# A change to a kernel

A Trainium2 kernel in raw Bass. Each change is traced through the code before it is run; then its result is given, and at the end why.

## The inputs

From the reference program:

~~~python
D_MODEL = 1024
BATCH = 1
SEQ = 1024
DEPTH = 1
DEC_BATCH = 8
DEC_SEQ = 16
PAST_LEN = 512
CHUNK = 64
Q_BLOCK = 128
N_HEADS = 8
QK_NOPE = 64
QK_ROPE = 32
V_HEAD = 64
Q_LORA = 256
KV_LORA = 128
ROPE_THETA = 10000.0
MLA_SCALE = (QK_NOPE + QK_ROPE) ** -0.5
CONV_WIDTH = 512
CONV_K = 3
MIX_WIDTH = N_HEADS * V_HEAD + CONV_WIDTH
IN_WIDTH = Q_LORA + KV_LORA + QK_ROPE + 3 * CONV_WIDTH
SPLITS = [Q_LORA, Q_LORA + KV_LORA, Q_LORA + KV_LORA + QK_ROPE,
          Q_LORA + KV_LORA + QK_ROPE + CONV_WIDTH, Q_LORA + KV_LORA + QK_ROPE + 2 * CONV_WIDTH]
N_MEM = 256
X_HEADS = 4
X_HEAD_DIM = D_MODEL // X_HEADS
X_SCALE = X_HEAD_DIM ** -0.5
N_GROUPS = 4
EXPERTS_PER_GROUP = 8
N_EXPERTS = N_GROUPS * EXPERTS_PER_GROUP
TOP_K = 2
D_EXPERT = 512
MOE_BLOCK = 128
ALPHA = (2 * DEPTH) ** 0.25
BETA = (8 * DEPTH) ** -0.25
LN_EPS = 1e-5
RMS_EPS = 1e-6
kernel_name = "hybrid_mla_shortconv_hiermoe_stream_step"
~~~

The reference program's inputs, by name, type and shape:

~~~text
x_prompt: float32 [1, 1024, 1024]
x_sample: float32 [8, 16, 1024]
cache_kv_latent: float32 [1, 8, 512, 128]
cache_k_rope: float32 [1, 8, 512, 32]
cache_conv: float32 [1, 8, 2, 512]
cache_mem_k: float32 [1, 8, 256, 4, 256]
cache_mem_v: float32 [1, 8, 256, 4, 256]
mem_prompt: float32 [1, 256, 1024]
w_in: float32 [1, 1024, 1952]
q_norm_g: float32 [1, 256]
kv_norm_g: float32 [1, 128]
w_uq: float32 [1, 256, 768]
w_ukv: float32 [1, 128, 1024]
conv_w: float32 [1, 3, 512]
w_out: float32 [1, 1024, 1024]
ln1_g: float32 [1, 1024]
ln1_b: float32 [1, 1024]
w_xq: float32 [1, 1024, 1024]
w_xk: float32 [1, 1024, 1024]
w_xv: float32 [1, 1024, 1024]
w_xo: float32 [1, 1024, 1024]
ln2_g: float32 [1, 1024]
ln2_b: float32 [1, 1024]
w_router_group: float32 [1, 1024, 4]
b_router_group: float32 [1, 4]
w_router_expert: float32 [1, 1024, 32]
b_router_expert: float32 [1, 4, 8]
w_exp_gate: float32 [1, 32, 1024, 512]
w_exp_up: float32 [1, 32, 1024, 512]
w_exp_down: float32 [1, 32, 512, 1024]
ln3_g: float32 [1, 1024]
ln3_b: float32 [1, 1024]
~~~

## The kernel

This version passes the check below. Parts that the changes do not touch are left out, as marked.

~~~python
import concourse.bass as bass
from concourse import mybir
from contextlib import ExitStack, contextmanager
def consts_table():
    import numpy as np
    p = np.arange(128)
    ident = np.eye(128, dtype=np.float32)
    tri = (p[:, None] < p[None, :]).astype(np.float32)
    ones = np.ones((128, 128), np.float32)
    half = 16
    inv = (np.float32(10000.0) ** (-np.arange(half, dtype=np.float32) / np.float32(half))).astype(np.float32)
    rope = np.zeros((128, 9, 64), np.float32)
# ... lines 13 to 17 left out
    iota = np.broadcast_to(p.astype(np.float32), (128, 128))
    slot = 2 * (128 * np.arange(9)[None, :, None] + p[:, None, None]) + np.arange(2)[None, None, :] + 1
    return np.ascontiguousarray(np.concatenate(
        [ident, tri, ones, rope.reshape(128, -1), iota, slot.reshape(128, -1).astype(np.float32)], 1), np.float32)
class Count:
    def __init__(self, name):
        self.name, self.fixed, self.local, self.turn = name, 0, 0, None
    def next(self, by=1):
        self.local += by
        return by
    def value(self):
        own = self.fixed + self.local
        return own if self.turn is None else own + self.turn[0] * self.turn[1]
# ... lines 31 to 36 left out
def encoder_layer_kernel(nc, A, O):
    f32, f32r, i32, u32 = mybir.dt.float32, mybir.dt.float32r, mybir.dt.int32, mybir.dt.uint32
    ALU, ACT, AX = mybir.AluOpType, mybir.ActivationFunctionType, mybir.AxisListType
    ds = bass.ds
    P, D, NT, PT = 128, 1024, 9, 8
    NB, ROWS, PAST = 8, 16, 512
    H, DN, DR, DV = 8, 64, 32, 64
# ... lines 44 to 46 left out
    XH, XD, MEM = 4, 256, 256
    NG, EG, NE, FE = 4, 8, 32, 512
    KT = D // P
# ... lines 50 to 88 left out
    with ctx:
        def sb(name, shape, dt=f32):
            return ctx.enter_context(nc.sbuf_tensor(name, shape, dt))[tuple(slice(None) for _ in shape)]
# ... lines 92 to 94 left out
        ident, tri, ones = (tables[:, i * P:(i + 1) * P] for i in range(3))
        rope = tables[:, 3 * P:3 * P + NT * 64].rearrange("p (t c) -> p t c", t=NT)
        iota = tables[:, 3 * P + NT * 64:4 * P + NT * 64]
        slot_id = tables[:, 4 * P + NT * 64:].rearrange("p (t k) -> p t k", k=2)
        with nc.sbuf_tensor("x_high0", [P, D], f32r) as first:
            x_high = [first[:, :]]
        conv_w = sb("conv_w_rows", [P, 3, CW])
        w_router = sb("w_router", [P, KT, NG + NE])
        b_router = sb("b_router", [P, NG + NE])
        logits = sb("logits", [P, NT, NG + NE])
        gates = sb("gates", [P, 2, NT])
        minus_half = sb("minus_half", [P, 2])
        shift_by = [sb(f"shift_by{u}", [P, 1]) for u in (0, 1)]
        zero_row = sb("zero_row", [2, CW])
        with nc.sbuf_tensor("x_high1", [P, D], f32r) as second:
# ... lines 110 to 117 left out
        moments = [sb(f"moments{u}", [P, 2]) for u in (0, 1)]
        rstd = [sb(f"rstd{u}", [P, 1]) for u in (0, 1)]
        xmax = [sb(f"xmax{u}", [P, XH]) for u in (0, 1)]
        xsum = [sb(f"xsum{u}", [P, XH]) for u in (0, 1)]
# ... lines 122 to 124 left out
        r_rank, r_expert, more_rank = (sb(n, [P, 2, NT]) for n in ("route_rank", "route_expert", "more_rank"))
        more_expert, more_from, more_sum = (sb(n, [P, 2 * NT]) for n in ("more_expert", "more_from", "more_sum"))
        ARENA, ROUNDED = 47872, 30720
        with nc.sbuf_tensor("arena", [P, ARENA], f32) as whole:
            arena = whole[:, :]
        with nc.sbuf_tensor("below", [P, 24576], f32) as lower:
            below = lower[:, :]
        LOWS = 39168 + 3 * D, 39168 + 7552
        x_low = []
        with nc.sbuf_tensor("below_lows", [P, LOWS[0]], f32), nc.sbuf_tensor("x_low0", [P, D], f32r) as first, \
                nc.sbuf_tensor("between_lows", [P, LOWS[1] - LOWS[0] - D], f32), nc.sbuf_tensor("x_low1", [P, D], f32r) as second:
            x_low += [first[:, :], second[:, :]]
# ... lines 137 to 162 left out
        VAL = ATT + 4096
        value = area(VAL, PT, H * DV)
# ... lines 165 to 167 left out
        def high(c):
            return rounded[:, c * 2 * D:c * 2 * D + D]
        def low(c):
            return rounded[:, c * 2 * D + D:(c + 1) * 2 * D]
# ... lines 172 to 195 left out
        wo_raw = [(ring[k % 4], *((3, 80) if k < 4 else (k - 4, (128, 48, 48, 96)[k - 4]))) for k in range(KT)]
# ... lines 197 to 216 left out
        xg, yo = ([beside[:, at + u * D:at + (u + 1) * D] for u in (0, 1)] for at in (4 * D, 6 * D))
# ... lines 218 to 220 left out
        def route(*dims):
            size = 1
            for d in dims:
                size *= d
            got, names = beside[:, at[0] - ROUNDED:at[0] - ROUNDED + size], "abc"[:len(dims)]
            at[0] += size
            return got if len(dims) == 1 else got.rearrange(f"p ({' '.join(names)}) -> p {' '.join(names)}",
                                                            **{c: d for c, d in zip(names, dims)})
        r_hot, r_prod, r_all = route(2, NT, NE), route(2, NT, NE), route(NT, NE)
        r_all = r_all.rearrange("p t (g e) -> p t g e", g=NG)
        picks = route(NT * NE)
        r_s4, r_group, r_gd, r_eg = (route(NT, NG) for _ in range(4))
# ... lines 233 to 239 stand in the diff
        r_cmp, r_cmp2 = r_prod.rearrange("p k t e -> p (k t e)")[:, 0:NE * NT].rearrange("p (e t) -> p e t", t=NT), \
            r_prod.rearrange("p k t e -> p (k t) e")
        sel_slot = rounded[:, 26624:26624 + 2 * PT * P].rearrange("p (k t c) -> p k t c", k=2, t=PT)
        sel_blk = rounded[:, 28672:28672 + 2 * NT * NE].rearrange("p (k t e) -> p k t e", k=2, t=NT)
# ... lines 244 to 253 left out
        T = [ctx.enter_context(nc.psum_tensor(f"T{u}", [P, 1024], f32)) for u in (0, 1)]
        M = [ctx.enter_context(nc.psum_tensor(f"M{u}", [P, 1024], f32)) for u in (0, 1)]
# ... lines 256 to 258 left out
        dve_step, pool_step = sem("dve_step"), sem("pool_step")
# ... lines 260 to 265 left out
        w_high, w_low, xT_low = (sem(n) for n in ("w_high", "w_low", "xT_low"))
# ... lines 267 to 283 left out
        ring_in = [sem(f"ring_in{r}") for r in range(4)]
        w_used = sem("w_used")
        rowsT_ps, rows_high, rows_low, o_low, product_ps = (sem(n) for n in ("rowsT_ps", "rows_high", "rows_low", "o_low", "product_ps"))
        sum_done, var_ready, rstd_ready, norm_ready, logits_done = (
            sem(n) for n in ("sum_done", "var_ready", "rstd_ready", "norm_ready", "logits_done"))
# ... lines 289 to 296 left out
        rank_ps, sel_ready, map_ps, plan_ready, routes_ready, more_step = (
            sem(n) for n in ("rank_ps", "sel_ready", "map_ps", "plan_ready", "routes_ready", "more_step"))
# ... lines 299 to 317 left out
        def in_turn(tiles, first, second):
            for n, tile in enumerate(tiles):
                first(*tile)
# ... lines 321 to 324 left out
        def _(sp):
# ... lines 326 to 332 left out
            for q in range(4):
                sp.dma_start(w_xk[:, 2 * q:2 * q + 2, :], by_rows("w_xk")[:, 2 * q:2 * q + 2, :]).then_inc(ring_in[q], 16)
# ... lines 335 to 343 left out
            for dst, src in ((q_gain, A["q_norm_g"]), (kv_gain, A["kv_norm_g"]), (b_router[:, 0:NG], A["b_router_group"]),
                             (b_router[:, NG:], A["b_router_expert"].rearrange("l g e -> l (g e)"))):
                sp.dma_start(dst, src.to_broadcast([P, dst.shape[1]])).then_inc(consts_in, 16)
            sp.dma_start(w_router[:, :, 0:NG], by_rows("w_router_group")).then_inc(consts_in, 16)
            sp.dma_start(w_router[:, :, NG:], by_rows("w_router_expert")).then_inc(consts_in, 16)
# ... lines 349 to 351 left out
            for k in (6, 7):
                sp.wait_ge(w_low, k - 5)
# ... lines 354 to 395 left out
            sp.dma_start(shift2, A["ln2_b"].to_broadcast([P, D])).then_inc(consts_in, 16)
            for k in range(3):
                sp.dma_start(conv_w[:, k, :], A["conv_w"][0, k:k + 1, :].to_broadcast([P, CW])).then_inc(consts_in, 16)
# ... lines 399 to 445 left out
            for dst, name in ((gain1, "ln1_g"), (shift1, "ln1_b")):
                sp.dma_start(dst, A[name].to_broadcast([P, D])).then_inc(ln_in, 16)
            load_conv(2)
            load_x(1)
            for k in range(6):
                sp.dma_start(wq_raw[k][0], w_xq_rows[:, k, :]).then_inc(ring_in[wq_raw[k][1]], 16)
# ... lines 452 to 463 left out
            for k in (6, 7):
                sp.wait_ge(w_low, 2 * KT + k - 5)
                sp.dma_start(wq_raw[k][0], w_xq_rows[:, k, :]).then_inc(ring_in[wq_raw[k][1]], 16)
            store_x1(PT - 1)
            sp.wait_ge(rows_low, NT)
            sp.dma_start(gain2, A["ln2_g"].to_broadcast([P, D])).then_inc(ln_in, 16)
# ... lines 470 to 472 left out
            sp.wait_ge(w_low, 3 * KT)
            for k in range(4):
                sp.dma_start(wo_raw[k][0], w_xo_rows[:, k, :]).then_inc(ring_in[wo_raw[k][1]], 16)
# ... lines 476 to 478 left out
            for k in range(4, KT):
                sp.wait_ge(w_low, 3 * KT + k - 3)
                sp.dma_start(wo_raw[k][0], w_xo_rows[:, k, :]).then_inc(ring_in[wo_raw[k][1]], 16)
# ... lines 482 to 544 left out
            sp.dma_start(gain3, A["ln3_g"].to_broadcast([P, D])).then_inc(ln_in, 16)
            sp.dma_start(shift3, A["ln3_b"].to_broadcast([P, D])).then_inc(ln_in, 16)
# ... lines 547 to 561 left out
        def _(pe):
# ... lines 563 to 581 left out
            for k in range(KT):
                if k % 2 == 0:
                    pe.wait_ge(ring_in[k // 2], 16)
# ... lines 585 to 599 left out
            def project(tiles):
# ... lines 601 to 607 left out
                for t, u, n in tiles:
                    pe.wait_ge(w_low, KT)
# ... lines 610 to 755 left out
            def chunks(rows):
# ... lines 757 to 769 left out
            for t in range(NT):
# ... lines 771 to 775 left out
                if t == 0:
                    pe.wait_ge(w_low, 2 * KT)
                if t > 1:
                    pe.wait_ge(sum_done, t - 1)
                for k in range(KT):
                    got = three_products(M[u], chunks(rows_hi[u]), chunks(rows_lo[u]), k)
                    if t == PT:
                        got.then_inc(w_used, 1)
# ... lines 784 to 789 left out
            def queries(j):
                pe.wait_ge(rows_high, NT + 2 * j + 2)
                pe.wait_ge(rows_low, NT + 2 * j + 2)
                for h in range(XH):
                    for c in (0, 1):
                        d = 2 * h + c
                        out = T[h // 2][:, (h % 2) * 512 + c * 256:(h % 2) * 512 + (c + 1) * 256]
                        for k in range(KT):
                            nc.tensor.matmul(out, high(k)[:, d * P:(d + 1) * P], x1T_hi[:, k, :], start=(k == 0), stop=False)
                            nc.tensor.matmul(out, high(k)[:, d * P:(d + 1) * P], x1T_lo[:, k, :], start=False, stop=False)
                            got = nc.tensor.matmul(out, low(k)[:, d * P:(d + 1) * P], x1T_hi[:, k, :], start=False, stop=(k == KT - 1))
# ... lines 801 to 827 left out
            pe.wait_ge(w_low, 3 * KT)
            queries(0)
            for j in range(PT // 2):
# ... lines 831 to 843 left out
                else:
# ... lines 845 to 847 left out
                    for k in range(KT):
                        three_products(T[1], hi, lo, k).then_inc(w_used, 1)
# ... lines 850 to 890 left out
            def outward(t, ks):
                u = t % 2
                for k in ks:
# ... lines 894 to 900 left out
                    if t == 0:
                        pe.wait_ge(w_low, 3 * KT + k + 1)
                    got = three_products(M[u], chunks(rows_hi[u]), chunks(rows_lo[u]), k)
                    if t == PT:
                        got.then_inc(w_used, 1)
# ... lines 906 to 913 left out
            def route_rows(t):
                pe.wait_ge(x2T_ready, t + 1)
                for k in range(KT):
                    got = nc.tensor.matmul(M[t % 2][:, 0:NG + NE], x2T[:, k, :], w_router[:, k, :], start=(k == 0), stop=(k == KT - 1))
# ... lines 918 to 938 left out
            weigh_memory_rows(NB - 1)
            turn_x2(PT - 1)
            turn_memory_rows(NB - 1)
# ... lines 942 to 956 stand in the diff
                    nc.tensor.matmul(M[1][:, 0:NE], sel_slot[:, k, t, :], sel_blk[:, k, t, :], start=(k == 0 and t == 0), stop=False)
            pe.wait_ge(softmax_in, 6)
            nc.tensor.matmul(ranks_last, tri, picks[:, PT * NE:], start=False, stop=True).then_inc(rank_ps, 1)
            pe.wait_ge(sel_ready, 2)
# ... lines 961 to 969 stand in the diff
                return got
            def gate_up(b, u, ks):
                for k in ks:
# ... lines 973 to 1007 left out
            def turn_rows(b, u, uses):
# ... lines 1009 to 1012 left out
                turn_strided(T[0], xg[u], KT).then_inc(xgT_ps, 1)
# ... lines 1014 to 1056 left out
        def _(act):
# ... lines 1058 to 1062 left out
            def split_gates(chunks):
                for k in chunks:
                    act.wait_ge(raw_in[2], 96 if k < 6 else 128)
                    nc.scalar.copy(high(k), w_stage[k]).then_inc(w_high, 1)
# ... lines 1067 to 1072 left out
            act.wait_ge(w_low, KT)
            act.wait_ge(mem_out, 32)
            def project(tiles):
# ... lines 1076 to 1079 left out
                for t, u, n in tiles:
                    act.wait_ge(latent_ps, t + 1)
                    nc.scalar.activation(cqn[u], M[u][:, 0:QL], ACT.Square, scale=float(QL) ** -0.5, accum_out=sumsq[u][:, 0:1])
                    nc.scalar.activation(sq_junk[:, u * KL:(u + 1) * KL], M[u][:, QL:QL + KL], ACT.Square, scale=float(KL) ** -0.5,
# ... lines 1084 to 1115 left out
            for c, src in enumerate((T[0], T[1], M[0], M[1])):
                act.wait_ge(value_ps, c + 1)
                nc.scalar.copy(value[:, 2 * c:2 * c + 2, :].rearrange("p i c -> p (i c)"), src[:, :]).then_inc(value_ready, 1)
# ... lines 1119 to 1145 left out
            for b in range(NB):
# ... lines 1147 to 1153 left out
                if b > 0:
                    act.wait_ge(w_low, KT + b - 1)
                nc.scalar.copy(high(b), w_out_raw[b]).then_inc(w_high, 1)
# ... lines 1157 to 1169 left out
            for k in range(KT):
                raw, slot, landed = wq_raw[k]
                act.wait_ge(ring_in[slot], landed)
                act.wait_ge(w_used, k + 1)
                nc.scalar.copy(high(k), raw).then_inc(w_high, 1)
            def turn_x1(t):
                act.wait_ge(rowsT_ps, NT + t + 1)
                nc.scalar.copy(x1T_hi[:, :, (t % 2) * P:(t % 2 + 1) * P], T[t % 2][:, :].rearrange("p (k c) -> p k c", k=KT)).then_inc(rows_high, 1)
            def queries(j):
                for h in range(XH):
# ... lines 1180 to 1185 stand in the diff
            queries(0)
            for j in range(PT // 2):
                if j < 3:
                    turn_x1(2 * j + 2)
# ... lines 1190 to 1192 left out
                for u in (0, 1):
                    act.wait_ge(negmax_ready, PT * H + 2 * j + u + 1)
                    for h in range(XH):
                        got = nc.scalar.activation(probs[u][:, h * MEM:(h + 1) * MEM], M[u][:, h * MEM:(h + 1) * MEM], ACT.Exp,
                                                   bias=xmax[u][:, h:h + 1], scale=1.0, accum_out=xsum[u][:, h:h + 1])
                    got.then_inc(exp_done, 1)
# ... lines 1199 to 1215 stand in the diff
                    act.wait_ge(norm_out[1], 16 * 4)
                for u in (0, 1):
                    got = nc.scalar.copy(oT[:, 2 * j + u, 0:4, :], M[0][:, :].rearrange("p (k u c) -> p k u c", k=4, u=2)[:, :, u, :])
                got.then_inc(oT_first, 1)
# ... lines 1220 to 1262 left out
            def split_gate_up(b, chunks):
                for c in chunks:
                    if c % 4 == 0:
                        act.wait_ge(raw_in[c // 4], 32 * b + 32)
                    if isinstance(b, int) and b == 0:
                        act.wait_ge(w_used, 2 * KT + c + 1)
                    else:
                        act.wait_ge(gu_used, 8 * b - 8 + c + 1)
                    nc.scalar.copy(high(c), w_raw[c // 4][:, c % 4, :]).then_inc(gu_high, 1)
            def split_down(b, chunks):
                for c in chunks:
                    if c == 0:
                        act.wait_ge(raw_in[2], 16 * b + 16 * KT + 16)
                    if isinstance(b, int) and b == 0:
                        act.wait_ge(w_used, 3 * KT)
                    else:
                        act.wait_ge(down_used, 4 * b - 4 + c + 1)
                    nc.scalar.copy(high(8 + c), w_raw[2][:, c, :]).then_inc(down_high, 1)
            def softmax(n, tiles):
                act.wait_ge(softmax_in, 3 * n + 1)
                nc.scalar.activation(r_eg[:, tiles, :], r_gd[:, tiles, :], ACT.Exp).then_inc(softmax_exp, 1)
                act.wait_ge(softmax_in, 3 * n + 2)
                nc.scalar.activation(r_e2[:, tiles], r_d2[:, tiles], ACT.Exp).then_inc(softmax_exp, 1)
            softmax(0, slice(0, PT))
# ... lines 1287 to 1292 stand in the diff
            def gathered_high(b, u):
                act.wait_ge(xgT_ps, b + 1)
                nc.scalar.copy(xT_parts[u][0], T[0][:, :]).then_inc(xgT_high, 1)
            def hidden_high(b, u):
# ... lines 1297 to 1304 left out
            for b in range(NE):
                u, coming = b % 2, b + 1 < NE
                if coming:
                    split_gate_up(b + 1, (0, 1))
                if b > 0:
                    hidden_high(b - 1, 1 - u)
                if coming:
                    split_gate_up(b + 1, (2, 3, 4))
                    gathered_high(b + 1, 1 - u)
                    split_gate_up(b + 1, (5, 6))
                silu(b, u)
                if coming:
                    split_gate_up(b + 1, (7,))
# ... lines 1318 to 1328 left out
            with act.Fori(0, MORE) as i:
                with act.If(i < more):
                    b = i + NE
                    split_gate_up(b, range(KT))
# ... lines 1333 to 1342 left out
            def square(p):
                u, t = p % 2, SEQ[p]
                act.wait_ge(logits_done, 2 + NT + p + 1)
                nc.scalar.activation(yk[t][:, 0, :], xl[t], ACT.Square, scale=1.0 / 32.0, bias=negmean[p % 3], accum_out=varsum[u]).then_inc(var_ready, 1)
            def normalise(p):
                u, t = p % 2, SEQ[p]
                act.wait_ge(norm_ready, NORMS + p + 1)
                nc.scalar.activation(xl[t], xl[t], ACT.Identity, scale=rstd[u][:, 0:1], bias=shift_by[u][:, 0:1]).then_inc(normed3, 1)
# ... lines 1351 to 1356 left out
        def _(dve):
            step = Count("dve")
# ... lines 1359 to 1365 left out
            def take_low(out, x, highs):
                return nc.vector.tensor_tensor(out, x, highs.bitcast(f32), ALU.subtract)
            def split_gates(chunks):
                for k in chunks:
                    dve.wait_ge(w_high, k + 1)
                    take_low(low(k), w_stage[k], high(k)).then_inc(w_low, 1)
# ... lines 1372 to 1378 left out
            def turn_rows(t, x, heads, rot):
                half = DR // 2
                cos = rope[:, ds(t, 1), 0:DR].to_broadcast([P, heads, DR])
                msin = rope[:, ds(t, 1), DR:DR + half].to_broadcast([P, heads, half])
                sin = rope[:, ds(t, 1), DR + half:].to_broadcast([P, heads, half])
# ... lines 1384 to 1386 left out
                nc.vector.tensor_tensor(b[:, :, half:], x[:, :, 0:half], sin, ALU.mult).then_inc(dve_step, step.next())
                dve.wait_ge(dve_step, step.value())
                return a, b
            def project(tiles):
                for t, u, n in tiles:
                    dve.wait_ge(xT_ready, 2 * t + 2)
                    take_low(x_low[u], T[u][:, :], x_high[u]).then_inc(xT_low, 1)
                for t, u, n in tiles:
# ... lines 1395 to 1399 left out
                    nc.vector.tensor_tensor(krpad[u][:, DN:].rearrange("p (h c) -> p h c", h=1), a, b, ALU.add).then_inc(norm_done, 1)
# ... lines 1401 to 1403 left out
                for t, u, n in tiles:
# ... lines 1405 to 1407 left out
                    nc.vector.tensor_tensor(x, a, b, ALU.add).then_inc(q_turned, 1)
            with dve.Fori(0, PT // 2) as j, step.loop(j, 4, PT // 2):
# ... lines 1410 to 1412 left out
            with dve.Fori(0, H // 2) as j, step.loop(j, 4 * PT, H // 2):
                for h, u, n in two(j):
                    dve.wait_ge(kT_ps, h + 3)
                    nc.vector.tensor_copy(kT[u][0:DN, :], M[1][0:DN, :]).then_inc(kT_ready, 1)
                    def row_max(n):
                        s, w = n % 2, (ORDER[n] + 1) * P
                        dve.wait_ge(s_ps, PT * h + n + 1)
                        nc.vector.memset(T[s][0:64, w - 64:w], FAR).then_inc(dve_step, step.next())
                        dve.wait_ge(dve_step, step.value())
                        nc.vector.tensor_reduce(negmax[s][:, 0:1], T[s][:, 0:w], AX.X, ALU.max, negate=True).then_inc(negmax_ready, 1)
# ... lines 1423 to 1429 left out
                    for n in range(PT):
# ... lines 1431 to 1434 left out
                        nc.vector.reciprocal(rinv[s][:, 0:1], rsum[s][:, 0:1]).then_inc(dve_step, step.next())
# ... lines 1436 to 1439 left out
                    dve.wait_ge(dve_step, step.value())
# ... lines 1441 to 1447 left out
            for b in range(NB):
                u = b % 2
                dve.wait_ge(sb_ps, b + 1)
                nc.vector.tensor_reduce(negmax[u][:, 0:1], M[u][:, 0:PAST + ROWS], AX.X, ALU.max, negate=True).then_inc(sb_negmax, 1)
                dve.wait_ge(sb_exp, b + 1)
                nc.vector.reciprocal(rinv[u][:, 0:1], rsum[u][:, 0:1]).then_inc(dve_step, step.next())
                dve.wait_ge(dve_step, step.value())
# ... lines 1455 to 1457 left out
                dve.wait_ge(w_high, KT + b + 1)
                take_low(low(b), w_out_raw[b], high(b)).then_inc(w_low, 1)
# ... lines 1460 to 1462 left out
            def add_rows(n, u, x, r):
                nc.vector.scalar_tensor_tensor(r[u], x[u], ALPHA, M[u][:, :], ALU.mult, ALU.add).then_inc(sum_done, 1)
                dve.wait_ge(sum_done, n + 1)
                nc.vector.bn_stats(stats[u][:, 0:6], r[u][:, 0:512])
                nc.vector.bn_stats(stats[u][:, 6:12], r[u][:, 512:]).then_inc(dve_step, step.next())
                dve.wait_ge(dve_step, step.value())
# ... lines 1469 to 1481 stand in the diff
                if t < PT:
                    take_low(rows_lo[u], T[u][:, :], rows_hi[u]).then_inc(rows_low, 1)
                else:
                    take_low(rows_lo[u][:, 0:512], mixTs.rearrange("p k c -> p (k c)"), rows_hi[u][:, 0:512])
                    take_low(rows_lo[u][:, 512:], T[u][:, 512:], rows_hi[u][:, 512:]).then_inc(rows_low, 1)
# ... lines 1487 to 1497 left out
            for k in range(KT):
                dve.wait_ge(w_high, 2 * KT + k + 1)
                take_low(low(k), wq_raw[k][0], high(k)).then_inc(w_low, 1)
            def turn_x1(t):
                dve.wait_ge(rows_high, NT + t + 1)
                at = slice((t % 2) * P, (t % 2 + 1) * P)
# ... lines 1504 to 1509 stand in the diff
            for j in range(PT // 2):
                if j < 3:
                    turn_x1(2 * j + 2)
# ... lines 1513 to 1515 left out
                for u in (0, 1):
                    dve.wait_ge(s_ps, PT * H + 2 * j + u + 1)
                    nc.vector.tensor_reduce(xmax[u][:, :], M[u][:, :].rearrange("p (h m) -> p h m", h=XH), AX.X, ALU.max,
                                            negate=True).then_inc(negmax_ready, 1)
                for u in (0, 1):
                    dve.wait_ge(exp_done, 2 + PT * H + 2 * j + u + 1)
                    nc.vector.reciprocal(xsum[u][:, :], xsum[u][:, :]).then_inc(dve_step, step.next())
                    dve.wait_ge(dve_step, step.value())
                    weights = probs[u].rearrange("p (h m) -> p h m", h=XH)
# ... lines 1525 to 1535 stand in the diff
                    dve.wait_ge(norm_out[1], 16 * 4)
                for u in (0, 1):
                    got = nc.vector.tensor_copy(oT[:, 2 * j + u, 4:8, :], M[1][:, :].rearrange("p (k u c) -> p k u c", k=4, u=2)[:, :, u, :])
                got.then_inc(oT_second, 1)
            nc.vector.memset(qx_b, 0.0).then_inc(dve_step, step.next())
            dve.wait_ge(dve_step, step.value())
            dve.wait_ge(qT_ready, H + 17 + 1)
            dve.wait_ge(ln_in, 48)
            def add_logits(t):
                dve.wait_ge(router_ps, t + 1)
                nc.vector.tensor_tensor(logits[:, t, :], M[t % 2][:, 0:NG + NE], b_router[:, :], ALU.add).then_inc(logits_done, 1)
            def then(ins):
                ins.then_inc(dve_step, step.next())
                dve.wait_ge(dve_step, step.value())
            def wide(x, *shape):
                return x.unsqueeze(len(x.shape)).to_broadcast([P, *shape])
            def first_largest(values, nt, n, best, first, scratch, pick):
                then(nc.vector.tensor_reduce(best, values, AX.X, ALU.max))
                then(nc.vector.tensor_tensor(scratch, values, wide(best, nt, n), ALU.is_equal))
                then(nc.vector.scalar_tensor_tensor(scratch, scratch, -64.0, iota[:, 0:n].unsqueeze(1).to_broadcast([P, nt, n]),
                                                    ALU.mult, ALU.add))
                then(nc.vector.tensor_reduce(first, scratch, AX.X, ALU.min))
# ... lines 1558 to 1574 stand in the diff
                                                  pick.unsqueeze(2).to_broadcast([P, nt, NG, EG]), wide(group, nt, NG, EG), ALU.mult)
                then(got)
                nc.vector.tensor_tensor(picks[:, tiles.start * NE:tiles.stop * NE].rearrange("p (t e) -> p t e", e=NE),
                                        r_hot[:, 0, tiles, :], r_hot[:, 1, tiles, :], ALU.add).then_inc(softmax_in, 1)
                for k in (0, 1):
                    nc.vector.tensor_tensor(sel_blk[:, k, tiles, :], r_hot[:, k, tiles, :],
                                            slot_id[:, tiles, k].unsqueeze(2).to_broadcast([P, nt, NE]), ALU.mult)
            def split_gate_up(b, chunks):
                for c in chunks:
                    dve.wait_ge(gu_high, 8 * b + c + 1)
                    take_low(low(c), w_raw[c // 4][:, c % 4, :], high(c)).then_inc(gu_low, 1)
            def split_down(b, chunks):
                for c in chunks:
                    dve.wait_ge(down_high, 4 * b + c + 1)
                    take_low(low(8 + c), w_raw[2][:, c, :], high(8 + c)).then_inc(down_low, 1)
            for t in range(NT):
                u = t % 2
                if t < PT:
# ... lines 1593 to 1599 left out
                    nc.vector.tensor_reduce(negmax[0][:, 0:1], T[1][:, 0:MEM], AX.X, ALU.max, negate=True).then_inc(sb_negmax, 1)
                    dve.wait_ge(sb_exp, NB + b + 1)
                    nc.vector.reciprocal(rinv[b % 2][:, 0:1], rsum[0][:, 0:1]).then_inc(sb_p, 1)
                    dve.wait_ge(product_ps, PT + t + 1)
# ... lines 1604 to 1610 stand in the diff
                if 0 < t < PT:
                    add_logits(t - 1)
                norm_rows(NT + t, u, xr2, res2, gain2, shift2).then_inc(norm_ready, 1)
            slots = slot_id.rearrange("p t k -> p k t")
            def find_slots(tiles, nt, part, out):
                hot, rank = r_hot[:, :, tiles, :], r_rank[:, :, tiles]
                dve.wait_ge(rank_ps, part + 1)
                counted = (T[1][:, 0:PT * NE], T[1][:, 512:512 + NE])[part].rearrange("p (t e) -> p t e", e=NE)
                for k in (0, 1):
                    got = nc.vector.tensor_tensor(r_prod[:, k, tiles, :], hot[:, k], counted, ALU.mult)
                then(got)
                then(nc.vector.tensor_reduce(rank, r_prod[:, :, tiles, :], AX.X, ALU.add))
                for k in (0, 1):
                    got = nc.vector.tensor_tensor(out[:, k], iota.unsqueeze(1).to_broadcast([P, nt, P]),
                                                  rank[:, k].unsqueeze(2).to_broadcast([P, nt, P]), ALU.is_equal)
                got.then_inc(sel_ready, 1)
            find_slots(slice(0, PT), PT, 0, sel_slot)
            add_logits(PT)
            pick_experts(slice(PT, NT), 1)
            find_slots(slice(PT, NT), 1, 1, sel_last)
            dve.wait_ge(map_ps, 1)
# ... lines 1632 to 1638 stand in the diff
            def hidden(b, u):
                dve.wait_ge(silu_ready, b + 1)
                nc.vector.tensor_tensor(hid[u], hid[u], M[0][:, 512:1024], ALU.mult).then_inc(hid_ready, 1)
# ... lines 1642 to 1671 stand in the diff
                u, coming = b % 2, b + 1 < NE
                if coming:
                    split_gate_up(b + 1, (0, 1))
                if b > 0:
                    hidden_low(b - 1, 1 - u)
                if coming:
                    split_gate_up(b + 1, (2, 3, 4))
                    gathered_low(b + 1, 1 - u)
                    split_gate_up(b + 1, (5, 6))
                hidden(b, u)
                if coming:
                    split_gate_up(b + 1, (7,))
# ... lines 1684 to 1687 left out
            with dve.Fori(0, MORE) as i:
                with dve.If(i < more):
                    b = i + NE
                    dve.wait_ge(ye_rows, b)
                    nc.vector.tensor_scalar(more_rank, r_rank, more_from[:, ds(i, 1)], None, ALU.subtract).then_inc(more_step, 1)
                    dve.wait_ge(more_step, 3 * i + 1)
                    for c in (0, 1):
                        nc.vector.scalar_tensor_tensor(more_blk[:, :, c].rearrange("p (k t) -> p k t", k=2), r_expert, more_expert[:, ds(i, 1)],
                                                       slots, ALU.is_equal, ALU.mult)
                    nc.vector.tensor_tensor(more_slot, iota.unsqueeze(1).to_broadcast([P, MORE, P]),
                                            more_rank.rearrange("p k t -> p (k t)").unsqueeze(2).to_broadcast([P, MORE, P]),
# ... lines 1699 to 1703 left out
                    nc.vector.scalar_tensor_tensor(route_out[:, NE:], M[1][:, 0:1], -1.0, r_map[:, 0:1], ALU.add, ALU.add).then_inc(more_step, 1)
                    dve.wait_ge(more_step, 3 * i + 3)
                    nc.vector.tensor_single_scalar(route_tok[:, NE:], route_out[:, NE:], 1, ALU.logical_shift_right).then_inc(routes_ready, 1)
                    split_gate_up(b, range(KT))
                    gathered_low(b, 0)
# ... lines 1709 to 1711 left out
            then(nc.vector.tensor_scalar(gates, gates, 1.0 / ALPHA, None, ALU.mult))
            for n, t in enumerate(BY_PE):
                for k in (0, 1):
                    got = nc.vector.tensor_scalar(diag[2 * n + k], ident, gates[:, k, t:t + 1], None, ALU.mult)
            got.then_inc(wukT_ready, 1)
            dve.wait_ge(ln_in, 48 + 16 * (NT + 2))
            def sum_rows(p):
                u, t = p % 2, SEQ[p]
                if t in BY_PE:
                    dve.wait_ge(picks_ps, BY_PE.index(t) + 1)
                    nc.vector.scalar_tensor_tensor(xl[t], xl[t], 1.0, T[BY_PE.index(t) % 2][:, :], ALU.mult, ALU.add,
                                                   accum_out=moments[u][:, 0:1]).then_inc(sum_done, 1)
                else:
                    dve.wait_ge(last_in[t], 16)
                    then(nc.vector.scalar_tensor_tensor(xl[t], yk[t][:, 0, :], gates[:, 0, t:t + 1], xl[t], ALU.mult, ALU.add))
                    nc.vector.scalar_tensor_tensor(xl[t], yk[t][:, 1, :], gates[:, 1, t:t + 1], xl[t], ALU.mult, ALU.add,
                                                   accum_out=moments[u][:, 0:1]).then_inc(sum_done, 1)
                dve.wait_ge(sum_done, NORMS + p + 1)
                nc.vector.tensor_scalar(negmean[p % 3], moments[u][:, 0:1], -1.0 / (32 * D), None, ALU.mult).then_inc(logits_done, 1)
            def shift_of(p):
                u = p % 2
                dve.wait_ge(rstd_ready, NORMS + p + 1)
                nc.vector.tensor_scalar(shift_by[u][:, 0:1], rstd[u][:, 0:1], negmean[p % 3], 32.0, ALU.mult, ALU.mult).then_inc(norm_ready, 1)
            def add_eps(p):
                u = p % 2
                dve.wait_ge(var_ready, NORMS + p + 1)
                nc.vector.tensor_scalar(moments[u][:, 1:2], varsum[u], 1.0, LN_EPS / ALPHA ** 2, ALU.mult, ALU.add).then_inc(softmax_in, 1)
            def add_shift(p):
                t = SEQ[p]
                dve.wait_ge(gain3_done, p + 1)
                nc.vector.tensor_tensor(xl[t], xl[t], M[1][:, :], ALU.add).then_inc(y_ready, 1)
            def centre_gain(p):
                u, t = p % 2, SEQ[p]
                then(nc.vector.tensor_scalar(meanof[u], moments[u][:, 0:1], -1.0 / D, None, ALU.mult))
                nc.vector.scalar_tensor_tensor(yk[t][:, 1, :], xl[t], meanof[u], M[0][:, :], ALU.add, ALU.mult).then_inc(dve_step, step.next())
            def scale_shift(p):
                u, t = p % 2, SEQ[p]
                dve.wait_ge(rstd_ready, NORMS + p + 1)
                nc.vector.scalar_tensor_tensor(xl[t], yk[t][:, 1, :], rstd[u][:, 0:1], M[1][:, :], ALU.mult, ALU.add).then_inc(y_ready, 1)
# ... lines 1751 to 1763 left out
            dve.wait_ge(dve_step, step.value())
# ... lines 1765 to 1769 left out
        def _(pool):
            step = Count("pool")
            nc.gpsimd.memset(minus_half[:, :], -0.5)
# ... lines 1773 to 1777 left out
            def inverse_root(out, x, eps):
                pool.sem_inc(waited, 1)
                nc.gpsimd.tensor_scalar(x, x, eps, None, ALU.add).then_inc(pool_step, step.next())
                pool.wait_ge(pool_step, step.value())
                return nc.gpsimd.tensor_tensor(out, x, minus_half[:, 0:x.shape[1]], ALU.pow)
# ... lines 1783 to 1786 left out
            with pool.Fori(0, PT // 2) as j, step.loop(j, 2, PT // 2):
# ... lines 1788 to 1796 left out
            def convolve(t):
# ... lines 1798 to 1803 left out
                nc.gpsimd.tensor_tensor(cv[:, 0:3, :], cv[:, 0:3, :], conv_w[:, :, :], ALU.mult).then_inc(pool_step, step.next())
                pool.wait_ge(pool_step, step.value())
                nc.gpsimd.tensor_tensor(out, cv[:, 0, :], cv[:, 1, :], ALU.add).then_inc(pool_step, step.next())
                pool.wait_ge(pool_step, step.value())
                nc.gpsimd.tensor_tensor(out, out, cv[:, 2, :], ALU.add).then_inc(pool_step, step.next())
                pool.wait_ge(pool_step, step.value())
                nc.gpsimd.tensor_tensor(out, out, cv[:, 3, :], ALU.mult).then_inc(conv_ready, 1)
            def deviation(n, u):
                pool.wait_ge(var_ready, n + 1)
                inverse_root(rstd[u][:, :], moments[u][:, 1:2], LN_EPS).then_inc(rstd_ready, 1)
# ... lines 1814 to 1820 left out
            def out_low(t):
                pool.wait_ge(rows_high, 2 * NT + t + 1)
                nc.gpsimd.tensor_tensor(rows_lo[t % 2], oT[:, t, :, :].rearrange("p k c -> p (k c)"), rows_hi[t % 2].bitcast(f32),
                                        ALU.subtract).then_inc(o_low, 1)
            out_low(0)
# ... lines 1826 to 1837 stand in the diff
            def gather(column, u):
                pool.sem_inc(waited, 1)
                nc.gpsimd.indirect_dma_start(out=xg[u], out_offset=None, in_=x2_dram,
                                             in_offset=bass.IndirectOffsetOnAxis(ap=route_tok[:, column:column + 1], axis=0),
# ... lines 1842 to 1866 left out
            def inverse_deviation(p):
# ... lines 1868 to 1871 left out
                nc.gpsimd.tensor_tensor(rstd[u][:, :], moments[u][:, 1:2], minus_half[:, 0:1], ALU.pow).then_inc(rstd_ready, 1)
# ... lines 1873 to 1891 left out
def kernel(**inputs):
# ... lines 1893 to 1898 left out
    for name in _INS:
        a = _np.ascontiguousarray(inputs[name])
        arrays[f"in_{name}"] = a
        ins[name] = nc.dram_tensor(f"in_{name}", a.shape, _mybir.dt.from_np(a.dtype), kind="ExternalInput").ap()
    arrays["in_tables"] = consts_table()
    ins["tables"] = nc.dram_tensor("in_tables", arrays["in_tables"].shape, _mybir.dt.float32, kind="ExternalInput").ap()
# ... lines 1905 to 1908 left out
    return tuple(r.results[0][f"out_{name}"] for name, _ in _OUTS)
~~~

## The check

Each version is built for the chip and then run in the instruction-level simulator with its race detector on. The run must end, and the outputs must be finite and agree with the reference within bounds. A version can fail by a data race, a semaphore race, a deadlock, NaN or inf, wrong values, a read of memory that it has not written, or a refusal by the build. The simulator fills memory that was never written with NaN and refuses most reads of bytes that still belong to an earlier tile.

## Change 1, to the kernel above

~~~diff
--- before.py
+++ after.py
@@ -233,7 +233,8 @@
         r_le, r_s8, r_pick1, r_pick2 = (route(NT, EG) for _ in range(4))
         assert at[0] <= 39168
         at[0] = 47360
-        r_best, r_first, r_v1, r_v2, r_d2, r_e2, r_sum, r_den, r_lim = (route(NT) for _ in range(9))
+        r_best, r_v1, r_v2, r_d2, r_e2, r_sum, r_den, r_lim = (route(NT) for _ in range(8))
+        r_first = route(3, NT)
         r_map = route(NE)
         r_count, r_over, r_end = (route(NE) for _ in range(3))
         assert at[0] <= ARENA
@@ -942,15 +943,16 @@
             route_rows(PT - 1)
             outward(PT, range(KT))
             pe.wait_ge(softmax_in, 3)
-            ranks, ranks_last, totals = T[1][:, 0:PT * NE], T[1][:, 512:512 + NE], T[1][:, 512 + NE:512 + 2 * NE]
+            ranks, ranks_last, totals = T[1][:, 0:PT * NE], T[1][:, 512:512 + NE], T[1][:, PT * NE:NT * NE]
             nc.tensor.matmul(ranks, tri, picks[:, 0:PT * NE], start=True, stop=False)
             for s in range(1, PT):
                 got = nc.tensor.matmul(ranks[:, s * NE:], ones, picks[:, 0:(PT - s) * NE], start=False, stop=(s == PT - 1))
             got.then_inc(rank_ps, 1)
+            for t in range(PT):
+                for counted in (ranks_last, totals):
+                    nc.tensor.matmul(counted, ones, picks[:, t * NE:(t + 1) * NE], start=(t == 0), stop=False)
             turn_x2(PT)
             route_rows(PT)
-            for t in range(PT):
-                nc.tensor.matmul(ranks_last, ones, picks[:, t * NE:(t + 1) * NE], start=(t == 0), stop=False)
             pe.wait_ge(sel_ready, 1)
             for k in (0, 1):
                 for t in range(PT):
@@ -961,9 +963,9 @@
             for k in (0, 1):
                 got = nc.tensor.matmul(M[1][:, 0:NE], sel_last[:, k, 0, :], sel_blk[:, k, PT, :], start=False, stop=(k == 1))
             got.then_inc(map_ps, 1)
-            for t in range(NT):
-                got = nc.tensor.matmul(totals, ones, picks[:, t * NE:(t + 1) * NE], start=(t == 0), stop=(t == PT))
-            got.then_inc(rank_ps, 1)
+            nc.tensor.matmul(totals, ones, picks[:, PT * NE:], start=False, stop=True).then_inc(rank_ps, 1)
+            for _ in range(20):
+                nc.tensor.matmul(M[0][:, 0:512], sel_slot[:, 0, 0, :], sel_slot[:, 0, 0:4, :], start=True, stop=True)
             def split_product(out, x, w, c, first, last):
                 for n, (xs, ws) in enumerate(((0, 0), (0, 1), (1, 0))):
                     got = nc.tensor.matmul(out, x[xs], (high, low)[ws](w)[:, c:c + 512], start=(first and n == 0), stop=(last and n == 2))
@@ -1180,6 +1182,12 @@
                     act.wait_ge(qT_ps, H + 4 * j + h + 1)
                     nc.scalar.mul(qxT_p[:, 2 * h:2 * h + 2, :].rearrange("p c q -> p (c q)"), T[h // 2][:, (h % 2) * 512:(h % 2 + 1) * 512],
                                   X_SCALE).then_inc(qT_ready, 1)
+            def split_out(chunks):
+                for k in chunks:
+                    raw, slot, landed = wo_raw[k]
+                    act.wait_ge(ring_in[slot], landed)
+                    act.wait_ge(w_used, KT + k + 1)
+                    nc.scalar.copy(high(k), raw).then_inc(w_high, 1)
             act.wait_ge(w_used, KT)
             turn_x1(0)
             turn_x1(1)
@@ -1199,17 +1207,16 @@
                 if j < 3:
                     queries(j + 1)
                 else:
-                    for k in range(KT):
-                        raw, slot, landed = wo_raw[k]
-                        act.wait_ge(ring_in[slot], landed)
-                        act.wait_ge(w_used, KT + k + 1)
-                        nc.scalar.copy(high(k), raw).then_inc(w_high, 1)
+                    split_out(range(5))
+                    act.wait_ge(w_used, 2 * KT)
                     nc.scalar.mul(q_sample, T[1][:, :], X_SCALE).then_inc(qT_ready, 1)
                 act.wait_ge(pT_ps, PT * H + 2 * j + 1)
                 nc.scalar.copy(probsT[:, :, 0:P], T[0][:, :].rearrange("p (k c) -> p k c", k=KT)).then_inc(probsT_first, 1)
                 if j == 3:
+                    split_out((5,))
                     act.wait_ge(pT_ps, PT * H + PT + 1)
                     nc.scalar.copy(qxT_s, T[0][:, :].rearrange("p (k c) -> p k c", k=KT)).then_inc(qT_ready, 1)
+                    split_out((6, 7))
                 act.wait_ge(av_ps, 2 * j + 1)
                 if j == 2:
                     act.wait_ge(norm_out[0], 16 * 5)
@@ -1287,6 +1294,7 @@
             split_gate_up(0, range(KT))
             turn_x2(PT)
             softmax(1, slice(PT, NT))
+            nc.scalar.activation(xsum[0][:, 0:1], minus_half[:, 0:1], ACT.Silu)
             def silu(b, u):
                 act.wait_ge(gu_used, 8 * b + 8)
                 nc.scalar.activation(hid[u], M[0][:, 0:512], ACT.Silu).then_inc(silu_ready, 1)
@@ -1469,13 +1477,11 @@
                 dve.sem_inc(waited, 1)
                 nc.vector.bn_aggr(moments[u][:, :], stats[u][:, :]).then_inc(var_ready, 1)
             def norm_rows(n, u, x, r, gain, shift):
+                dve.wait_ge(var_ready, n + 1)
+                nc.vector.scalar_tensor_tensor(r[u], r[u], moments[u][:, 0:1], gain, ALU.subtract, ALU.mult).then_inc(dve_step, step.next())
+                dve.wait_ge(dve_step, step.value())
                 dve.wait_ge(rstd_ready, n + 1)
-                nc.vector.tensor_scalar(r[u], r[u], moments[u][:, 0:1], rstd[u][:, 0:1], ALU.subtract, ALU.mult)\
-                    .then_inc(dve_step, step.next())
-                dve.wait_ge(dve_step, step.value())
-                nc.vector.tensor_tensor(r[u], r[u], gain, ALU.mult).then_inc(dve_step, step.next())
-                dve.wait_ge(dve_step, step.value())
-                return nc.vector.tensor_tensor(x[u], r[u], shift, ALU.add)
+                return nc.vector.scalar_tensor_tensor(x[u], r[u], rstd[u][:, 0:1], shift, ALU.mult, ALU.add)
             def mix_low(t):
                 u = t % 2
                 dve.wait_ge(rows_high, t + 1)
@@ -1504,6 +1510,10 @@
                 take_low(x1T_lo[:, :, at], T[t % 2][:, :].rearrange("p (k c) -> p k c", k=KT), x1T_hi[:, :, at]).then_inc(rows_low, 1)
             turn_x1(0)
             turn_x1(1)
+            def split_out(chunks):
+                for k in chunks:
+                    dve.wait_ge(w_high, 3 * KT + k + 1)
+                    take_low(low(k), wo_raw[k][0], high(k)).then_inc(w_low, 1)
             norm_rows(PT - 1, 1, xr, res, gain1, shift1).then_inc(norm_ready, 1)
             add_first(PT)
             norm_rows(PT, 0, xr, res, gain1, shift1).then_inc(norm_ready, 1)
@@ -1525,11 +1535,11 @@
                     nc.vector.tensor_tensor(weights, weights, xsum[u][:, :].unsqueeze(2).to_broadcast([P, XH, MEM]),
                                             ALU.mult).then_inc(probs_ready, 1)
                 if j == 3:
-                    for k in range(KT):
-                        dve.wait_ge(w_high, 3 * KT + k + 1)
-                        take_low(low(k), wo_raw[k][0], high(k)).then_inc(w_low, 1)
+                    split_out(range(5))
                 dve.wait_ge(pT_ps, PT * H + 2 * j + 2)
                 nc.vector.tensor_copy(probsT[:, :, P:], T[1][:, :].rearrange("p (k c) -> p k c", k=KT)).then_inc(probsT_second, 1)
+                if j == 3:
+                    split_out(range(5, KT))
                 dve.wait_ge(av_ps, 2 * j + 2)
                 if j == 2:
                     dve.wait_ge(norm_out[0], 16 * 5)
@@ -1558,17 +1568,18 @@
                 then(nc.vector.tensor_tensor(pick, scratch, wide(first, nt, n), ALU.is_equal))
             def pick_experts(tiles, nt):
                 lg, le = logits[:, tiles, 0:NG], logits[:, tiles, NG:].rearrange("p t (g e) -> p t g e", g=NG)
-                best, first, v1, v2, d2 = (x[:, tiles] for x in (r_best, r_first, r_v1, r_v2, r_d2))
+                best, v1, v2, d2 = (x[:, tiles] for x in (r_best, r_v1, r_v2, r_d2))
+                first = [r_first[:, i, tiles] for i in range(3)]
                 s4, group, gd = (x[:, tiles, :] for x in (r_s4, r_group, r_gd))
                 l8, s8, pick1, pick2 = (x[:, tiles, :] for x in (r_le, r_s8, r_pick1, r_pick2))
                 dve.wait_ge(logits_done, 2 + tiles.stop)
-                first_largest(lg, nt, NG, best, first, s4, group)
+                first_largest(lg, nt, NG, best, first[0], s4, group)
                 nc.vector.tensor_tensor(gd, lg, wide(best, nt, NG), ALU.subtract).then_inc(softmax_in, 1)
                 then(nc.vector.tensor_tensor(r_all[:, tiles], le, wide(group, nt, NG, EG), ALU.mult))
                 then(nc.vector.tensor_reduce(l8, r_all[:, tiles].rearrange("p t g e -> p t e g"), AX.X, ALU.add))
-                first_largest(l8, nt, EG, v1, first, s8, pick1)
+                first_largest(l8, nt, EG, v1, first[1], s8, pick1)
                 then(nc.vector.scalar_tensor_tensor(l8, pick1, FAR, l8, ALU.mult, ALU.add))
-                first_largest(l8, nt, EG, v2, first, s8, pick2)
+                first_largest(l8, nt, EG, v2, first[2], s8, pick2)
                 nc.vector.tensor_tensor(d2, v2, v1, ALU.subtract).then_inc(softmax_in, 1)
                 for k, pick in ((0, pick1), (1, pick2)):
                     got = nc.vector.tensor_tensor(r_hot[:, k, tiles, :].rearrange("p t (g e) -> p t g e", g=NG),
@@ -1604,7 +1615,7 @@
                 else:
                     add_logits(PT - 1)
                     pick_experts(slice(0, PT), PT)
-                    split_gate_up(0, range(4))
+                    split_gate_up(0, range(5))
                     dve.wait_ge(w_used, 3 * KT)
                 dve.wait_ge(x_in[u], 16 * (3 * (5 - u) + t // 2 + 1))
                 add_rows(NT + t, u, xr2, res2)
@@ -1632,7 +1643,6 @@
             then(nc.vector.tensor_scalar(r_map, M[1][:, 0:NE], 0.0, 8192.0, ALU.is_equal, ALU.mult))
             then(nc.vector.scalar_tensor_tensor(route_out[:, 0:NE], M[1][:, 0:NE], -1.0, r_map, ALU.add, ALU.add))
             nc.vector.tensor_single_scalar(route_tok[:, 0:NE], route_out[:, 0:NE], 1, ALU.logical_shift_right).then_inc(routes_ready, 1)
-            split_gate_up(0, range(4, KT))
             def gathered_low(b, u):
                 dve.wait_ge(xgT_high, b + 1)
                 take_low(xT_parts[u][1], T[0][:, :], xT_parts[u][0]).then_inc(xgT_low, 1)
@@ -1642,30 +1652,31 @@
             def hidden_low(b, u):
                 dve.wait_ge(hidT_high, b + 1)
                 take_low(hidT_parts[u][1], T[1][:, 0:512], hidT_parts[u][0]).then_inc(hidT_low, 1)
-            gathered_low(0, 0)
+            split_gate_up(0, range(5, KT))
             dve.wait_ge(softmax_exp, 4)
             then(nc.vector.tensor_reduce(r_sum, r_eg, AX.X, ALU.add))
             then(nc.vector.scalar_tensor_tensor(r_den, r_e2, 1.0, r_sum, ALU.add, ALU.mult))
             then(nc.vector.reciprocal(gates[:, 0, :], r_den))
-            then(nc.vector.tensor_tensor(gates[:, 1, :], gates[:, 0, :], r_e2, ALU.mult))
+            nc.vector.tensor_tensor(gates[:, 1, :], gates[:, 0, :], r_e2, ALU.mult)
+            for k in (0, 1):
+                got = nc.vector.scalar_tensor_tensor(r_expert[:, k, :], r_first[:, 0, :], float(EG), r_first[:, 1 + k, :], ALU.mult, ALU.add)
+            then(got)
+            nc.vector.tensor_scalar(r_expert, r_expert, 64.0 * (EG + 1), None, ALU.add)
             dve.wait_ge(rank_ps, 3)
-            then(nc.vector.tensor_copy(r_count, T[1][:, 512 + NE:512 + 2 * NE]))
+            nc.vector.tensor_copy(r_count, T[1][:, PT * NE:NT * NE])
             then(nc.vector.tensor_scalar(r_lim, iota[:, 0:NT], 1.0, float(P), ALU.add, ALU.mult))
             then(nc.vector.tensor_tensor(r_cmp, r_count.unsqueeze(2).to_broadcast([P, NE, NT]), r_lim.unsqueeze(1).to_broadcast([P, NE, NT]), ALU.is_gt))
             then(nc.vector.tensor_reduce(r_over, r_cmp, AX.X, ALU.add))
             then(nc.vector.tensor_tensor_scan(r_end, ones[:, 0:NE], r_over, 0.0, ALU.mult, ALU.add))
             then(nc.vector.tensor_tensor(r_cmp2, iota[:, 0:MORE].unsqueeze(2).to_broadcast([P, MORE, NE]),
                                          r_end.unsqueeze(1).to_broadcast([P, MORE, NE]), ALU.is_ge))
+            gathered_low(0, 0)
             then(nc.vector.tensor_reduce(more_expert, r_cmp2, AX.X, ALU.add))
-            then(nc.vector.tensor_scalar(more_expert, more_expert, float(NE - 1), None, ALU.min))
+            nc.vector.tensor_scalar(more_expert, more_expert, float(NE - 1), None, ALU.min)
             then(nc.vector.tensor_tensor(r_cmp2, r_cmp2, r_over.unsqueeze(1).to_broadcast([P, MORE, NE]), ALU.mult))
             then(nc.vector.tensor_reduce(more_sum, r_cmp2, AX.X, ALU.add))
             then(nc.vector.scalar_tensor_tensor(more_from, more_sum, -1.0, iota[:, 0:MORE], ALU.mult, ALU.add))
             then(nc.vector.tensor_scalar(more_from, more_from, 1.0, float(P), ALU.add, ALU.mult))
-            for k in (0, 1):
-                got = nc.vector.tensor_tensor(r_prod[:, k], r_hot[:, k], iota[:, 0:NE].unsqueeze(1).to_broadcast([P, NT, NE]), ALU.mult)
-            then(got)
-            then(nc.vector.tensor_reduce(r_expert, r_prod, AX.X, ALU.add))
             nc.vector.tensor_copy(plan[0:1, 0:MORE], more_expert[0:1, :])
             nc.vector.tensor_copy(plan[0:1, MORE:MORE + 1], r_end[0:1, NE - 1:NE]).then_inc(plan_ready, 1)
             for b in range(NE):
@@ -1826,12 +1837,12 @@
             for t in range(PT):
                 if t < PT - 1:
                     out_low(t + 1)
+                else:
+                    nc.gpsimd.memset(xg[0], 0.0)
+                    nc.gpsimd.memset(xg[1], 0.0)
                 deviation(NT + t, t % 2)
             out_low(PT)
             deviation(NT + PT, 0)
-            nc.gpsimd.memset(xg[0], 0.0)
-            nc.gpsimd.memset(xg[1], 0.0).then_inc(pool_step, step.next())
-            pool.wait_ge(pool_step, step.value())
             pool.wait_ge(norm_out[0], 16 * 10)
             pool.wait_ge(norm_out[1], 16 * 8)
             pool.wait_ge(routes_ready, 1)
~~~

### Trace

1. Hunks in diff order.
 - Scratch: `r_first` becomes `route(3, NT)`.
 - PE counts: `totals` moves to `T[1][:, PT*NE:NT*NE]`. The first eight of its matmuls and the first eight of `ranks_last` are issued right after the first `rank_ps` increment. 20 dummy matmuls go into `M[0][:, 0:512]`.
 - ACT: `split_out` splits the w_xo loop (`w_high`, `w_used`, `ring_in`). A `Silu` goes into `xsum[0]`.
 - DVE: `norm_rows` uses two fused operations. `split_out` is used there too. `first` becomes three slices. `split_gate_up(0, …)` is cut at 5. The plan block is reordered, and `r_expert` is computed from `r_first`.
 - Pool: the `xg` memsets move into the loop and lose their `pool_step` wait.

2. Scratch space. The names now take 8·9 + 27 + 32 + 3·32 = 227 columns, so `at[0]` is 47360 + 227 = 47587 against `assert at[0] <= ARENA` (47872). Each `r_first[:, i, tiles]` is [P, nt], the shape that `wide` had. This is in bounds.

3. Values of `r_expert`. `first` is the minimum of iota − 64 where equal, hence index − 64. Then (g − 64)·8 + (e − 64) = 8g + e − 576, and the added `64.0 * (EG + 1)` is 576. `r_first` is written for all nine tiles by the two `pick_experts` calls, both earlier on DVE. The values agree with the removed reduction.

4. `norm_rows`. (r − mean)·gain·rstd + shift is the old formula. `dve.wait_ge(var_ready, n + 1)` is met by DVE's own `bn_aggr`. Of `moments[u]`, Pool's `inverse_root` writes only `[:, 1:2]`, while DVE reads `[:, 0:1]`, so the bytes are disjoint. `rstd[u]` is rewritten only after the `var_ready` of a later norm, which follows the second operation on DVE. The one step between the two operations is waited on. `gain` is read before the `rstd_ready` wait, but `dve.wait_ge(ln_in, 48)` is printed ahead of the second norm's loop; the first norm's wait is among lines left out.

5. Could `split_out` form a cycle? SP loads k = 4 after `w_low` 25, which DVE gives after its k = 0. ACT does k = 0..4, and DVE follows with `split_out(range(5))` needing only `w_high` 29. ACT then waits `w_used` 2·KT, which PE gives in the sample query, and writes `q_sample` and `probsT_first`. DVE writes `probsT_second` without needing k = 5. ACT's k = 5 raw needs `w_low` 26, already given. For k = 6 and 7, SP waits `w_low` 27 and 28, also given by the first five. `pT_ps` 73 depends on the sample transpose; its PE lines are left out. No printed wait closes a circle.

6. `split_gate_up(0, range(5))`. c = 4 on DVE needs `gu_high` 5, hence `w_used` 2·KT + 5 from PE's `outward(PT, …)`, issued before its wait on `softmax_in` 3, and `raw_in[1]` 32. The load of `w_raw[1]` is in lines left out. ACT already did chunks 0..7 before `turn_x2(PT)`. Nothing printed is contradicted.

7. Pool memsets. They carry no increment, and the gather later writes `xg`. Each Q7 core takes the next instruction only after its share of the previous one, so the `pool_step` wait inside `deviation(NT + PT - 1, …)` covers both. The removed line used the same mechanism for `xg[0]`. What else lived at `beside[4*D…]` one step earlier is in lines left out.

8. Dummy matmuls. `sel_slot[:, 0, 0, :]` and `sel_slot[:, 0, 0:4, :]` are 128 and 512 columns of written bytes, and the output is one bank. The last reader of M[0] is `add_logits(PT)`, which precedes `sel_ready` 2 on DVE; PE waited for that. Later overwrites of the sources that follow `xgT_ps` come after the dummies, because TensorE matmuls complete in order. The `Silu` reads `minus_half`, filled at the start of the Pool block, and `xsum[0]` has no later printed reader.

9. The plan block. `gates[:, 1, :]`, `r_count` and the minimum of `more_expert` lose their own waits, but a later `then` on the same engine is waited on before each next use. `r_cmp` reads `r_count` after the `then` on `r_lim`. `gathered_low(0, 0)` follows `split_gate_up(0, range(5, KT))`, so the first gate_up has its weights. `rank_ps` 3 comes from PE after `sel_ready` 2, which DVE gave earlier. No cycle appears.

10. PSUM flags. Does the start of `totals` harm `ranks`? Columns 256:288 lie in the first 2 KiB bank of T[1], with `ranks` at 0:256. The Trainium skill (PSUM) says that `first_mm` clears the written bits of the whole bank, not the data. `ranks` has already had its last matmul, so its values stay. `ranks_last` is alone in the second bank. The last accumulation at `start=False` finds bits set for both. The sums are right.

11. Bank access. `got.then_inc(rank_ps, 1)` is attached to the last `ranks` matmul. PE then issues, with no wait, eight matmuls into `totals`, first bank of T[1], alternating with `ranks_last`. DVE's `find_slots(…, PT, 0, …)` waits `rank_ps` 1 and reads `T[1][:, 0:PT * NE]`, the same bank on all partitions. Does anything order these? Before that read, DVE waits on `gu_high` 5 and `w_used` 3·KT (from `outward(PT)`, before the ranks), `x_in`, and Pool's `rstd_ready`. None is raised by PE after `totals`. PE's own wait for DVE's norm is in or after `turn_x2(PT)`, and its `sel_ready` 1 wait is later still. So writes for t = 0..7 and the read are unordered.

12. Did the old code have this? There the early counts went to column 512, the other bank. Old `totals` ran only after `pe.wait_ge(sel_ready, 2)`, which follows DVE's reads of both parts. The move removes that separation. The PSUM page says a TensorE write and a VectorE read in one bank and quadrant at the same time collide even at disjoint columns, and that the guard must be by bank, not address.

13. How likely is overlap in time? After `softmax_in` 3, DVE still has two `sel_blk` products, five subtractions of 1024 columns, the addition and the norm, while PE has only some two dozen short matmuls. The accesses will probably be apart in time, so a check of actual cycles or of bytes alone could let it through. A check by ordered waits at bank granularity would report it.

14. Weighing. Values, space and waits hold where printed. The remaining fault is the unordered same-bank pair: PE's `totals` writes against DVE's read of `ranks`. The forecast is a race by PSUM bank, with real doubt because the byte ranges are disjoint and the timing is wide.

Verdict before the run: it fails with a data race (chance of passing: 46 in 100).

### Result

The version failed with a data race.

~~~text
PsumBankConflict: PSUM bank conflict (core 0): DVE READ(T1) and the earlier PE WRITE(T1) both use PSUM bank 2, partitions 0-31, and nothing orders them: the earlier instruction is PE instruction #4244 and engine DVE is only synchronized with PE instructions through #4228.
Prior Instruction I-4748 :  PE Matmult out=[dt.float32@T1_set+256:[[1024, 128], [1, 32]]] in=[dt.float32@beside_set+7808:[[17152, 128], [1, 32]], dt.float32@tables_set+256:[[1106, 128], [1, 128]]] start_tensor_calc=False stop_tensor_calc=False tile_size=(128, 128) tile_position=(0, 0) 
Current Instruction I-11581 : DVE TensorTensor wait:S[rank_ps]>=1 out=[dt.float32@beside_set+6720:[[17152, 128], [1, 256]]] in=[dt.float32@beside_set+6144:[[17152, 128], [1, 256]], dt.float32@T1_set:[[1024, 128], [1, 256]]] op=AluOpType.mult 
~~~

## Trying a fix

Step 11 found this fault. PE #4244, I-4748, writes `totals` at T1+256, while DVE's I-11581, behind `rank_ps` 1, reads T1 columns 0 to 255 of the same PSUM bank 2. DVE's knowledge of PE ends at #4228. The writes must wait for `sel_ready` 1.

~~~diff
--- before.py
+++ after.py
@@ -950,9 +950,10 @@
             got.then_inc(rank_ps, 1)
             for t in range(PT):
-                for counted in (ranks_last, totals):
-                    nc.tensor.matmul(counted, ones, picks[:, t * NE:(t + 1) * NE], start=(t == 0), stop=False)
+                nc.tensor.matmul(ranks_last, ones, picks[:, t * NE:(t + 1) * NE], start=(t == 0), stop=False)
             turn_x2(PT)
             route_rows(PT)
             pe.wait_ge(sel_ready, 1)
+            for t in range(PT):
+                nc.tensor.matmul(totals, ones, picks[:, t * NE:(t + 1) * NE], start=(t == 0), stop=False)
             for k in (0, 1):
                 for t in range(PT):
~~~

DVE raises `sel_ready` 1 after its only read of `ranks`, so all `totals` writes follow it. The early `ranks_last` writes use the other bank, which DVE reads only after `rank_ps` 2. The last `totals` matmul still raises `rank_ps` 3. No count, space or start flag changes. The remaining risk is a second fault hidden behind this one, likely in the reordered plan block, the dummy matmuls or left-out lines. Chance of passing: 85 in 100.

The patched version passed the check.

The pass confirms that ordering the early `totals` writes behind `sel_ready` 1 closes the fault and that no second one appears; no chip ran the patched version. It is a cure. It gives up part of the change: eight `totals` matmuls no longer run before `turn_x2(PT)`, beside DVE's work. The forecast's "only read of `ranks`" is false: `for k in (0, 1)` reads it twice, both times before `sel_ready` 1.

## Why change 1 failed

The rule is the PSUM page's: guard by bank and quadrant, not address. In the kernel before the change, the early counts went to column 512, the other bank, and `totals` ran after `pe.wait_ge(sel_ready, 2)`, behind both of DVE's `find_slots` calls.

The page says simultaneous accesses collide on a chip, even at disjoint columns. Whether they would meet in time is not run; DVE's five subtractions make it unlikely.

The trace in hindsight. Step 11 decided it, finding the bank and the missing wait; step 12 named the protection that was removed. The result settles step 13's doubt: the check goes by ordering at bank level, so disjoint columns and distance in time do not excuse the pair. Steps 4, 5, 6 and 7 rested partly on left-out lines (the first norm's `ln_in` wait, PE's sample transpose, the load of `w_raw[1]`, earlier users of `beside`); the patched version's pass shows only that the check found no fault there.

To carry over. When matmuls are moved ahead of a wait or their output to new PSUM columns, list every other engine's access to that 2 KiB bank in the 32-partition quadrants that the matmuls write, and find a wait ordering each pair; a semaphore on an earlier matmul does not cover later ones.
